# A change to a kernel

A Trainium2 kernel in raw Bass for eight cores. Each change is traced through the code before it is run; then its result is given, and at the end why.

## The inputs

From the reference program:

~~~python
D_MODEL = 1024
BATCH = 8
SEQ = 4096
DEPTH = 1
N_RET_HEADS = 4
RET_QK_DIM = 128
RET_V_DIM = 2 * RET_QK_DIM
RET_QK_W = N_RET_HEADS * RET_QK_DIM
RET_V_W = N_RET_HEADS * RET_V_DIM
CHUNK = 128
ROPE_BASE = 10000.0
POOL_WINDOWS = (2, 4, 8, 16)
POOL_GROUPS = len(POOL_WINDOWS)
POOL_GROUP_DIM = 128
POOL_W = POOL_GROUPS * POOL_GROUP_DIM
D_FF = 4 * D_MODEL
IN_COLS = 2 * RET_QK_W + 2 * RET_V_W + POOL_W + 2 * D_MODEL
EPS = 1e-6
def setup_inputs(seed: int = 0) -> dict:
    key = jax.random.key(seed)
    ks = jax.random.split(key, 16)
    L = DEPTH
    f32 = jnp.float32
    def nrm(k, shape, fan_in):
        return jax.random.normal(k, shape, f32) * (fan_in ** -0.5)
    def gain(k, shape):
        return 1.0 + 0.02 * jax.random.normal(k, shape, f32)
    return {
        "x": jax.random.normal(ks[0], (BATCH, SEQ, D_MODEL), f32),
        "ln_mix": gain(ks[1], (L, D_MODEL)),
        "w_in": nrm(ks[2], (L, D_MODEL, IN_COLS), D_MODEL),
        "b_gate": 0.02 * jax.random.normal(ks[3], (L, 2 * D_MODEL), f32),
        "gn_gain": gain(ks[4], (L, RET_V_W)),
        "w_ret_up": nrm(ks[5], (L, RET_V_W, D_MODEL), RET_V_W),
        "pool_w": nrm(ks[6], (L, POOL_GROUPS, POOL_GROUP_DIM, POOL_GROUP_DIM), POOL_GROUP_DIM),
        "pool_scale": gain(ks[7], (L, POOL_W)),
        "w_pool_up": nrm(ks[8], (L, POOL_W, D_MODEL), POOL_W),
        "w_o": nrm(ks[9], (L, D_MODEL, D_MODEL), D_MODEL),
        "ln_mlp": gain(ks[10], (L, D_MODEL)),
        "w_up": nrm(ks[11], (L, D_MODEL, D_FF), D_MODEL),
        "w_down": nrm(ks[12], (L, D_FF, D_MODEL), D_FF),
        "ln_final": gain(ks[13], (D_MODEL,)),
    }
~~~

## The kernel

This version passes the check below. Parts that the changes do not touch are left out, as marked.

~~~python
import numpy as np
import ml_dtypes
from contextlib import ExitStack
import concourse.bass as bass
import concourse.mybir as mybir
from concourse.bass_utils import run_bass_kernel_spmd
F32 = mybir.dt.float32
BF16 = mybir.dt.bfloat16
I32 = mybir.dt.int32
AF = mybir.ActivationFunctionType
ALU = mybir.AluOpType
D = 1024
SEQ = 4096
NB = 8
H = 4
DK = 128
DV = 256
TT = 1024
HT = TT // 2
NTB = TT // 128
NT = SEQ // TT
NCH = 32
NRING = 5
EPS = 1e-6
GAM = [1.0 - 2.0 ** (-5.0 - h) for h in range(H)]
MAGIC = 1597463007.0
C_G, C_Q, C_V0, C_K, C_V1, C_GA0, C_PU, C_GA1, C_RET0, C_POOL, C_RET1, C_WO = 0, 2, 3, 4, 5, 6, 7, 8, 11, 12, 13, 14
C_UP = (16, 18, 22, 26)
C_DN = (20, 24, 28, 30)
FFN = (("up", 0), ("up", 1), ("dn", 0), ("up", 2), ("dn", 1), ("up", 3), ("dn", 2), ("dn", 3))
def retention_steps():
    names = []
    for i in range(NTB + 2):
        if i < NTB:
            names.append(("dk", i))
        if 1 <= i <= NTB:
            names.append(("kv1", i - 1))
        if i < NTB:
            names.append(("sc", i))
        if 1 <= i <= NTB:
            names.append(("o", i - 1))
        if 2 <= i:
            names.append(("gt", i - 2))
        if i < NTB:
            names.append(("kv0", i))
    return names
STEPS = retention_steps()
K_STEPS = 7
GATE_ORDER = (("ga", 0, 0), ("ga", 0, 1), ("pu", 0, 0), ("ga", 1, 0), ("ga", 1, 1), ("pu", 0, 1),
              ("ga", 2, 0), ("ga", 2, 1), ("ga", 3, 0), ("ga", 3, 1))
def psum_groups():
    names = []
    main, small = [0], [0]
    def big(*name):
        names.append((name, main[0] % 4))
        main[0] += 1
    def little(*name):
        names.append((name, 4 + small[0] % 2))
        small[0] += 1
    def step(s, kind, i):
        if kind == "o":
            names.append((("o", s, i, 0), 6))
            names.append((("o", s, i, 1), 7))
        elif kind in ("kv0", "kv1"):
            little("kv", s, i, int(kind[2]))
        else:
            little(kind, s, i)
    def n1(s, tb):
        little("n1", s, tb)
    for s in range(NT):
        for i in range(2):
            for tb in range(NTB):
                if s == 0 and i == 0:
                    n1(0, tb)
                big("g", s, i, tb)
# ... lines 76 to 89 left out
        for kind, i, half in GATE_ORDER:
            for cb in range(4):
                big(kind, s, i, half, cb)
                step(s, *STEPS[n])
                n += 1
                if kind == "ga" and i == 3:
                    big("yp", s, half, cb)
        for half in range(2):
            for cb in range(8):
                big("ret", s, half, cb)
                big("pool", s, half, cb)
                if half == 0 and cb == 4:
                    step(s, *STEPS[n])
                    n += 1
# ... lines 104 to 109 left out
        for kind, u in FFN:
            if kind == "up":
                for half in range(2):
                    for n in range(8):
                        big("up", s, u, half, n)
                        if u == 0 and half == 0 and n in (0, 2):
                            little("n2", s, 6 + n // 2)
            else:
                for tb in range(NTB):
                    big("dn", s, u, tb, 0)
                    big("dn", s, u, tb, 1)
                    if s < NT - 1 and u in (1, 2) and tb % 2 == 1:
                        n1(s + 1, (u - 1) * 4 + tb // 2)
    used = [0] * 8
# ... lines 124 to 128 left out
def build_program():
    nc = bass.Bass("TRN2", target_bir_lowering=False, dynamic_dma_scratch_size=4096)
    x_d = nc.dram_tensor("x", [SEQ, D], F32, kind="ExternalInput").ap()
    wall_d = nc.dram_tensor("wall", [NCH, 128, 4096], F32, kind="ExternalInput").ap()
    cos_d = nc.dram_tensor("cosT", [SEQ, 64], F32, kind="ExternalInput").ap()
    sin_d = nc.dram_tensor("sinT", [SEQ, 64], F32, kind="ExternalInput").ap()
    cf_d = nc.dram_tensor("cf", [128, 240], F32, kind="ExternalInput").ap()
    rows_d = nc.dram_tensor("rows", [128, 3072], F32, kind="ExternalInput").ap()
    cb_d = nc.dram_tensor("cb", [128, 1152], BF16, kind="ExternalInput").ap()
    pw_d = nc.dram_tensor("pw", [128, 512], F32, kind="ExternalInput").ap()
    out_d = nc.dram_tensor("out", [SEQ, D], F32, kind="ExternalOutput").ap()
    with ExitStack() as es:
        def sb(name, shape, dt):
            return es.enter_context(nc.sbuf_tensor(name, shape, dt))
        def sem(name):
            return es.enter_context(nc.semaphore(name))
# ... lines 145 to 149 left out
        vzx = sb("vzx", [128, 8192], BF16)
        pbf = sb("pbf", [128, 4, TT], BF16)
        scr = sb("scr", [128, 2048], F32)
        xn = [sb("xn%d" % i, [128, D], BF16) for i in range(2)]
# ... lines 154 to 157 left out
        Sbf = [sb("Sbf%d" % i, [128, H, DV], BF16) for i in range(2)]
        uh = sb("uh", [128, 4, 528], F32)
        ptmp = [sb("ptmp%d" % i, [128, 528], F32) for i in range(2)]
        cst = sb("cst", [128, 2, NTB, 64], F32)
        cf = sb("cfs", [128, 240], F32)
        rows = [sb("rows%d" % i, [128, 1024], F32) for i in range(3)]
        cbt = sb("cbs", [128, 1152], BF16)
        pwb = sb("pwb", [128, 4, 128], BF16)
        stat = sb("stat", [128, 160], F32)
        ps = [es.enter_context(nc.psum_tensor("ps%d" % i, [128, 512], F32)) for i in range(8)]
        ps_full = [sem("ps_full%d" % i) for i in range(8)]
        ps_free = [sem("ps_free%d" % i) for i in range(8)]
        l_ring = [sem("l_ring%d" % i) for i in range(NRING)]
        l_x0 = [sem("l_x0_%d" % i) for i in range(NTB)]
        l_xin = [sem("l_xin%d" % i) for i in range(4)]
        l_res = [sem("l_res%d" % i) for i in range(NTB)]
        l_cos, l_sin = sem("l_cos"), sem("l_sin")
        l_cf, l_cb, l_pw = sem("l_cf"), sem("l_cb"), sem("l_pw")
        l_rows = [sem("l_rows%d" % i) for i in range(3)]
        st_out = sem("st_out")
        s_init = sem("s_init")
        s_sg = sem("s_sg")
        s_sq1, s_sq2, s_sqf = sem("s_sq1"), sem("s_sq2"), sem("s_sqf")
        s_rms1, s_rms2, s_rmsf = sem("s_rms1"), sem("s_rms2"), sem("s_rmsf")
        s_inv1, s_inv2, s_invf = sem("s_inv1"), sem("s_inv2"), sem("s_invf")
        s_xn1, s_xn2 = sem("s_xn1"), sem("s_xn2")
        s_rot = sem("s_rot")
        s_sbf = sem("s_sbf")
        s_gn, s_nmr, s_idn = sem("s_gn"), sem("s_nmr"), sem("s_idn")
        s_pl, s_pbf, s_carry = sem("s_pl"), sem("s_pbf"), sem("s_carry")
        s_mix = sem("s_mix")
        s_a2P, s_a2D = sem("s_a2P"), sem("s_a2D")
        s_fin = sem("s_fin")
        gate = [g[:, :].rearrange("p (b t) -> p b t", b=16) for g in gx]
        xr = [gx[tb // 4][:, (tb % 4) * 2048:(tb % 4 + 1) * 2048].bitcast(F32) for tb in range(NTB)]
        mixedT = hT
        sg = sgh[:, :].rearrange("p (b c) -> p b c", b=NTB)
        h2T = sgh[:, :].rearrange("p (k t) -> p k t", k=8)
        vv = mem[:, 0:8192].rearrange("p (b c) -> p b c", b=NTB)
        gatedT = mem[:, 0:8192].rearrange("p (b k t) -> p b k t", b=NTB, k=8)
        qT = mem[:, 8192:12288].rearrange("p (b h c) -> p b h c", b=NTB, h=H)
        krot = mem[:, 12288:16384].rearrange("p (b c) -> p b c", b=NTB)
        aT = [mem[:, i * 8192:(i + 1) * 8192].rearrange("p (n t) -> p n t", n=8) for i in range(2)]
        vz = vzx[:, :].rearrange("p (b c) -> p b c", b=NTB)
        xin = [vzx[:, i * 2048:(i + 1) * 2048].bitcast(F32) for i in range(4)]
        cmask = cf[:, 0:128]
        vzs = cf[:, 128:132]
        bgT = cf[:, 132:148]
        g_mix = cf[:, 148:156]
        g_pool = cf[:, 164:168]
        invcnt = cf[:, 176:240].rearrange("p (g j) -> p g j", g=4)
        gn_row, mlp_row, fin_row = rows
        ident = cbt[:, 0:128]
        diagq = cbt[:, 128:640].rearrange("p (h c) -> p h c", h=H)
        diagk = cbt[:, 640:1152].rearrange("p (h c) -> p h c", h=H)
        ssq = [stat[:, i * 8:(i + 1) * 8] for i in range(3)]
        rms = [stat[:, 24 + i * 8:32 + i * 8] for i in range(3)]
        inv = [stat[:, 48 + i * 8:56 + i * 8] for i in range(3)]
        bst = stat[:, 72:96].rearrange("p (h s) -> p h s", h=H)
        mv = stat[:, 96:104].rearrange("p (h s) -> p h s", h=H)
        nmr, gv, gy, gt, gh = (stat[:, 104 + 4 * i:108 + 4 * i] for i in range(5))
        fx = stat[:, 124:140]
        epsc = stat[:, 140:141]
        G = psum_groups()
        def bank(*name):
            return ps[G[name][0]]
        def full(*name):
            return ps_full[G[name][0]], G[name][1]
        def free(*name):
            return ps_free[G[name][0]], G[name][1]
        def x_block(s, tb):
            return x_d[s * TT + tb * 128:s * TT + (tb + 1) * 128, :]
        def x_src(s, tb):
            return xr[tb] if s == 0 else xin[tb % 4]
        def x_loaded(s, tb):
            return (l_x0[tb], 16) if s == 0 else (l_xin[tb % 4], 16 * (2 * (s - 1) + tb // 4 + 1))
        def last_group(p):
            s, c = divmod(p, NCH)
            if c < 2:
                return ("g", s, c, 7)
            if c < 11:
                return (("q", s, 7), ("v", s, 0, 7), ("k", s, 7), ("v", s, 1, 7), ("ga", s, 0, 1, 3), ("pu", s, 0, 1, 3),
                        ("ga", s, 1, 1, 3), ("ga", s, 2, 1, 3), ("ga", s, 3, 1, 3))[c - 2]
            if c < 16:
                return (("ret", s, 1, 3), ("pool", s, 1, 7), ("ret", s, 1, 7), ("wo", s, 7, 0), ("wo", s, 7, 1))[c - 11]
            kind, u = FFN[(c - 16) // 2]
            return (kind, s, u, 1, 3 + 4 * (c % 2)) if kind == "up" else (kind, s, u, 7, c % 2)
        def sync_program(sp):
            def load_angles(s):
                if s > 0:
                    sp.wait_ge(*free("k", s - 1, 7))
                sp.dma_start(out=cst[:, 0], in_=cos_d[s * TT:(s + 1) * TT, :].rearrange("(c p) f -> p c f", p=128)).then_inc(l_cos, 16)
                sp.dma_start(out=cst[:, 1], in_=sin_d[s * TT:(s + 1) * TT, :].rearrange("(c p) f -> p c f", p=128)).then_inc(l_sin, 16)
            def load_residual(s, half):
                sp.wait_ge(*free("pool", s, half, 7))
                for tb in range(4 * half, 4 * half + 4):
                    sp.dma_start(out=xr[tb], in_=x_block(s, tb)).then_inc(l_res[tb], 16)
            def load_next_x(s, tb):
                if tb >= 4:
                    sp.wait_ge(s_xn1, NTB * s + tb - 3)
                else:
                    sp.wait_ge(*full("kv", s - 1, 7, 1))
                sp.dma_start(out=xin[tb % 4], in_=x_block(s, tb)).then_inc(l_xin[tb % 4], 16)
            def load_row(i):
                sp.dma_start(out=rows[i][:], in_=rows_d[:, i * 1024:(i + 1) * 1024]).then_inc(l_rows[i], 16)
            def store_out(s, tb):
                sp.wait_ge(s_fin, NTB * s + tb + 1)
                sp.dma_start(out=out_d[s * TT + tb * 128:s * TT + (tb + 1) * 128, :], in_=xr[tb]).then_inc(st_out, 16)
# ... lines 266 to 286 left out
        def tensor_program(pe):
            def claim(*name):
                b, n = G[name]
                if n > 1:
                    pe.wait_ge(ps_free[b], n - 1)
                return ps[b]
            def weights(s, c):
                p = s * NCH + c
                pe.wait_ge(l_ring[p % NRING], 16 * (p // NRING + 1))
                return ring[p % NRING][:, :].rearrange("p (k c) -> p k c", k=4 if c == C_POOL else 8)
            def gemm(out, pairs, done):
                for i, (lhsT, rhs) in enumerate(pairs):
                    ins = pe.matmul(out, lhsT=lhsT, rhs=rhs, start=i == 0, stop=i == len(pairs) - 1)
                ins.then_inc(done, 1)
            def transposes(pb, src, done):
                pv = pb[:].bitcast(BF16).rearrange("p (k c) -> p k c", k=8)
                for kc in range(8):
                    ins = pe.transpose(out=pv[:, kc, :], in_=src[:, kc * 128:(kc + 1) * 128], identity=ident)
                ins.then_inc(done, 1)
            def norm1T(s, tb):
                pb = claim("n1", s, tb)
                pe.wait_ge(s_xn1, NTB * s + tb + 1)
                transposes(pb, xn[tb % 2], full("n1", s, tb)[0])
            def norm2T(s, tb):
                pb = claim("n2", s, tb)
                pe.wait_ge(s_xn2, NTB * s + tb + 1)
                transposes(pb, xn[tb % 2], full("n2", s, tb)[0])
            def rows(w, tb, *name):
                pb = claim(*name)
                gemm(pb[:], [(hT[:, kc, tb * 128:(tb + 1) * 128], w[:, kc, :]) for kc in range(8)], full(*name)[0])
            def cols(w, cb, src, half, *name):
                pb = claim(*name)
                gemm(pb[:], [(w[:, kc, cb * 128:(cb + 1) * 128], src[:, kc, half * HT:(half + 1) * HT]) for kc in range(8)], full(*name)[0])
            def diag_q(s, tb):
                pb = claim("dq", s, tb)
                pe.wait_ge(s_rot, 2 * NTB * s + tb + 1)
                for h in range(H):
                    ins = pe.matmul(pb[:, h * 128:(h + 1) * 128], lhsT=qrot[tb % 2][:, h * 128:(h + 1) * 128], rhs=diagq[:, h, :],
                                    start=True, stop=True)
                ins.then_inc(full("dq", s, tb)[0], 1)
            def step(s, kind, i):
                if kind == "dk":
                    pb = claim("dk", s, i)
                    pe.wait_ge(s_rot, 2 * NTB * s + NTB + i + 1)
                    for h in range(H):
                        ins = pe.matmul(pb[:, h * 128:(h + 1) * 128], lhsT=krot[:, i, h * 128:(h + 1) * 128], rhs=diagk[:, h, :],
                                        start=True, stop=True)
                    ins.then_inc(full("dk", s, i)[0], 1)
                elif kind == "sc":
                    pb = claim("sc", s, i)
                    pe.wait_ge(*free("dq", s, i))
                    pe.wait_ge(*free("dk", s, i))
                    for h in range(H):
                        ins = pe.matmul(pb[:, h * 128:(h + 1) * 128], lhsT=kT[i % 2][:, h, :], rhs=qT[:, i, h, :], start=True, stop=True)
                    ins.then_inc(full("sc", s, i)[0], 1)
                elif kind == "o":
                    for hp in range(2):
                        po = claim("o", s, i, hp)
                        if hp == 0:
                            pe.wait_ge(*free("sc", s, i))
                            if NTB * s + i > 0:
                                pe.wait_ge(s_sbf, NTB * s + i)
                        for hl in range(2):
                            h = hp * 2 + hl
                            o_ = po[:, hl * 256:(hl + 1) * 256]
                            pe.matmul(o_, lhsT=sT[i % 2][:, h, :], rhs=vv[:, i, h * 256:(h + 1) * 256], start=True, stop=False)
                            ins = pe.matmul(o_, lhsT=qT[:, i, h, :], rhs=Sbf[i % 2][:, h, :], start=False, stop=True)
                        ins.then_inc(full("o", s, i, hp)[0], 1)
                elif kind == "gt":
                    pb = claim("gt", s, i)
                    pe.wait_ge(*free("o", s, i, 1))
                    transposes(pb, sg[:, i, :], full("gt", s, i)[0])
                else:
                    hp = int(kind[2])
                    pk = claim("kv", s, i, hp)
                    pe.wait_ge(*free("v", s, 1, i))
                    for hl in range(2):
                        h = hp * 2 + hl
                        ins = pe.matmul(pk[:, hl * 256:(hl + 1) * 256], lhsT=krot[:, i, h * 128:(h + 1) * 128],
                                        rhs=vz[:, i, h * 256:(h + 1) * 256], start=True, stop=True)
                    ins.then_inc(full("kv", s, i, hp)[0], 1)
            pe.wait_ge(l_cb, 16)
            pe.wait_ge(s_init, 4)
            for s in range(NT):
                for i in range(2):
# ... lines 372 to 399 left out
                for kind, i, half in GATE_ORDER:
# ... lines 401 to 406 left out
                    for cb in range(4):
# ... lines 408 to 410 left out
                        if kind == "ga" and i == 3:
                            pb = claim("yp", s, half, cb)
                            if s == 0:
                                pe.wait_ge(l_pw, 16)
                            pe.wait_ge(s_pbf, 8 * s + 4 * half + cb + 1)
                            gemm(pb[:], [(pwb[:, cb, :], pbf[:, cb, half * HT:(half + 1) * HT])], full("yp", s, half, cb)[0])
                wret = [weights(s, C_RET0)]
                wpool = weights(s, C_POOL)
                for half in range(2):
                    for tb in range(4 * half, 4 * half + 4):
                        pe.wait_ge(*free("gt", s, tb))
                    for g in range(4):
                        pe.wait_ge(*free("yp", s, half, g))
# ... lines 424 to 444 left out
                for kind, u in FFN:
                    if kind == "up":
                        w = [weights(s, C_UP[u]), weights(s, C_UP[u] + 1)]
                        for half in range(2):
# ... lines 449 to 451 left out
                            for n in range(8):
                                cols(w[n // 4], n % 4, h2T, half, "up", s, u, half, n)
                                if u == 0 and half == 0 and n in (0, 2):
                                    norm2T(s, 6 + n // 2)
                    else:
                        w = [weights(s, C_DN[u]), weights(s, C_DN[u] + 1)]
                        for tb in range(NTB):
# ... lines 459 to 461 left out
                            for i in range(2):
                                pb = claim("dn", s, u, tb, i)
                                gemm(pb[:], [(aT[u % 2][:, kc, tb * 128:(tb + 1) * 128], w[i][:, kc, :]) for kc in range(8)],
                                     full("dn", s, u, tb, i)[0])
                            if s < NT - 1 and u in (1, 2) and tb % 2 == 1:
                                norm1T(s + 1, (u - 1) * 4 + tb // 2)
        def scalar_program(act):
            def rms_of(k, n, tb, src, s_sq, s_rms):
                act.activation(out=xn[tb % 2][:], in_=src, func=AF.Square, accum_out=ssq[k][:, tb:tb + 1]).then_inc(s_sq, 1)
                act.wait_ge(s_sq, n)
                act.activation(out=rms[k][:, tb:tb + 1], in_=ssq[k][:, tb:tb + 1], func=AF.Sqrt, scale=1.0 / D, bias=epsc).then_inc(s_rms, 1)
            def norm1_a(s, tb):
                act.wait_ge(*x_loaded(s, tb))
                if tb >= 2:
                    act.wait_ge(*full("n1", s, tb - 2))
                rms_of(0, NTB * s + tb + 1, tb, x_src(s, tb), s_sq1, s_rms1)
            def norm2_a(s, tb):
                act.wait_ge(*free("wo", s, tb, 1))
                if tb >= 2:
                    act.wait_ge(*full("n2", s, tb - 2))
                rms_of(1, NTB * s + tb + 1, tb, xr[tb], s_sq2, s_rms2)
            def final_a(s, tb):
                act.wait_ge(*free("dn", s, 3, tb, 1))
                rms_of(2, NTB * s + tb + 1, tb, xr[tb], s_sqf, s_rmsf)
            def evict(dst, src, *name, gain=1.0):
                act.wait_ge(*full(*name))
                act.activation(out=dst, in_=src, func=AF.Copy, scale=gain).then_inc(free(*name)[0], 1)
            def evictT(dst, *name):
                evict(dst, bank(*name)[:].bitcast(BF16).rearrange("p (k c) -> p k c", k=8), *name)
            def heads(*name):
                return bank(*name)[:].rearrange("p (h c) -> p h c", h=H)
            def values(s, i, tb):
                pb = bank("v", s, i, tb)
                act.wait_ge(*full("v", s, i, tb))
                act.activation(out=vv[:, tb, i * 512:(i + 1) * 512], in_=pb[:], func=AF.Copy)
                for hl in range(2):
                    h = 2 * i + hl
                    ins = act.activation(out=vz[:, tb, h * 256:(h + 1) * 256], in_=pb[:, hl * 256:(hl + 1) * 256], func=AF.Copy,
                                         scale=vzs[:, h:h + 1])
                ins.then_inc(free("v", s, i, tb)[0], 1)
            def state_copy(s, i):
                act.wait_ge(*free("kv", s, i, 1))
                act.activation(out=Sbf[(i + 1) % 2][:], in_=St[:], func=AF.Copy).then_inc(s_sbf, 1)
            def group_norm(s, i):
                act.wait_ge(s_nmr, NTB * s + i + 1)
                for h in range(H):
                    o_ = bank("o", s, i, h // 2)[:, (h % 2) * 256:(h % 2 + 1) * 256]
                    ins = act.activation(out=o_, in_=o_, func=AF.Identity, scale=gy[:, h:h + 1], bias=nmr[:, h:h + 1])
                ins.then_inc(s_idn, 1)
            def step(s, kind, i):
                if kind == "dk":
                    evict(kT[i % 2][:], heads("dk", s, i), "dk", s, i)
                    if i >= 2:
                        group_norm(s, i - 2)
                elif kind == "kv1":
                    if i == NTB - 1:
                        group_norm(s, NTB - 2)
                    state_copy(s, i)
                elif kind == "gt":
                    evictT(gatedT[:, i], "gt", s, i)
                    if i == NTB - 2:
                        group_norm(s, NTB - 1)
            act.wait_ge(s_init, 4)
            act.wait_ge(l_cf, 16)
            for s in range(NT):
                if s == 0:
                    for tb in range(NTB):
                        norm1_a(0, tb)
                for i in range(2):
                    for tb in range(NTB):
# ... lines 532 to 535 left out
                        act.activation(out=scr[:, (tb % 4) * 512:(tb % 4 + 1) * 512], in_=bank("g", s, i, tb)[:],
                                       func=AF.Silu).then_inc(free("g", s, i, tb)[0], 1)
                for tb in range(NTB):
                    values(s, 0, tb)
# ... lines 540 to 551 left out
                for kind, i, half in GATE_ORDER:
                    if kind == "pu" and 2 * s + half > 0:
                        act.wait_ge(s_carry, 2 * s + half)
                    for cb in range(4):
                        name = (kind, s, i, half, cb)
                        act.wait_ge(*full(*name))
                        if kind == "pu":
                            act.activation(out=uh[:, cb, 16:528], in_=bank(*name)[:], func=AF.Copy).then_inc(free(*name)[0], 1)
                        else:
                            blk = 4 * i + cb
                            act.activation(out=gate[half][:, blk, :], in_=bank(*name)[:], func=AF.Sigmoid,
                                           bias=bgT[:, blk:blk + 1]).then_inc(free(*name)[0], 1)
                        step(s, *STEPS[n])
                        n += 1
                        if kind == "ga" and i == 3:
                            evict(pbf[:, cb, half * HT:(half + 1) * HT], bank("yp", s, half, cb)[:], "yp", s, half, cb, gain=g_pool[:, cb:cb + 1])
                step(s, *STEPS[n])
                for tb in range(NTB):
                    norm2_a(s, tb)
                    if tb >= 3 and tb % 2 == 1:
                        evictT(h2T[:, :, (tb - 2) * 128:(tb - 1) * 128], "n2", s, tb - 2)
                for kind, u in FFN:
                    if kind == "up":
                        for half in range(2):
                            for n in range(8):
# ... lines 577 to 580 left out
                                act.activation(out=scr[:, (n % 4) * 512:(n % 4 + 1) * 512], in_=bank("up", s, u, half, n)[:],
                                               func=AF.Relu).then_inc(free("up", s, u, half, n)[0], 1)
                                if u == 0 and half == 0 and n == 2:
                                    evictT(h2T[:, :, 7 * 128:TT], "n2", s, 7)
                    else:
# ... lines 586 to 592 left out
        def vector_program(dve):
            def norm1_b(s, tb):
                n = NTB * s + tb + 1
                dve.wait_ge(s_rms1, n)
                dve.reciprocal(out=inv[0][:, tb:tb + 1], in_=rms[0][:, tb:tb + 1]).then_inc(s_inv1, 1)
                dve.wait_ge(s_inv1, n)
                dve.tensor_scalar(out=xn[tb % 2][:], in0=x_src(s, tb), scalar1=inv[0][:, tb:tb + 1], scalar2=None,
                                  op0=ALU.mult).then_inc(s_xn1, 1)
            def norm1_evict(s, tb):
                dve.wait_ge(*full("n1", s, tb))
                dve.tensor_tensor(out=hT[:, :, tb * 128:(tb + 1) * 128],
                                  in0=bank("n1", s, tb)[:].bitcast(BF16).rearrange("p (k c) -> p k c", k=8),
                                  in1=g_mix.unsqueeze(2).broadcast_to([128, 8, 128]), op=ALU.mult).then_inc(free("n1", s, tb)[0], 1)
            def gate_gain(s, i, tb):
                n = 16 * s + 8 * i + tb
                dve.wait_ge(*free("g", s, i, tb))
                if n == 0:
                    dve.wait_ge(l_rows[0], 16)
                dve.tensor_tensor(out=sg[:, tb, i * 512:(i + 1) * 512], in0=scr[:, (tb % 4) * 512:(tb % 4 + 1) * 512],
                                  in1=gn_row[:, i * 512:(i + 1) * 512], op=ALU.mult).then_inc(s_sg, 1)
            def norm2_b(s, tb):
                n = NTB * s + tb + 1
                dve.wait_ge(s_rms2, n)
                dve.reciprocal(out=inv[1][:, tb:tb + 1], in_=rms[1][:, tb:tb + 1]).then_inc(s_inv2, 1)
                dve.wait_ge(s_inv2, n)
                if n == 1:
                    dve.wait_ge(l_rows[1], 16)
                dve.scalar_tensor_tensor(out=xn[tb % 2][:], in0=xr[tb], scalar=inv[1][:, tb:tb + 1], in1=mlp_row[:], op0=ALU.mult,
                                         op1=ALU.mult).then_inc(s_xn2, 1)
            def final_b(s, tb):
                n = NTB * s + tb + 1
                dve.wait_ge(s_rmsf, n)
                dve.reciprocal(out=inv[2][:, tb:tb + 1], in_=rms[2][:, tb:tb + 1]).then_inc(s_invf, 1)
                dve.wait_ge(s_invf, n)
                if n == 1:
                    dve.wait_ge(l_rows[2], 16)
                dve.scalar_tensor_tensor(out=xr[tb], in0=xr[tb], scalar=inv[2][:, tb:tb + 1], in1=fin_row[:], op0=ALU.mult,
                                         op1=ALU.mult).then_inc(s_fin, 1)
            def evictT(dst, *name):
                dve.wait_ge(*full(*name))
                dve.tensor_copy(out=dst, in_=bank(*name)[:].bitcast(BF16).rearrange("p (k c) -> p k c", k=8)).then_inc(free(*name)[0], 1)
            def add_rows(tb, i, *name):
                x_ = xr[tb][:, i * 512:(i + 1) * 512]
                dve.wait_ge(*full(*name))
                dve.tensor_tensor(out=x_, in0=bank(*name)[:], in1=x_, op=ALU.add).then_inc(free(*name)[0], 1)
            def rotary(s, j, tb):
                n = 2 * NTB * s + NTB * j + tb
                name = ("qk"[j], s, tb)
                pb = bank(*name)
                pv = pb[:].rearrange("p (h t f) -> p h t f", h=H, t=2)
                t1 = scr[:, (tb % 2) * 1024:(tb % 2) * 1024 + 512].rearrange("p (h t f) -> p h t f", h=H, t=2)
                t2 = scr[:, (tb % 2) * 1024 + 512:(tb % 2) * 1024 + 1024].rearrange("p (h t f) -> p h t f", h=H, t=2)
                cosb = cst[:, 0, tb, :].unsqueeze(1).unsqueeze(1).broadcast_to([128, H, 2, 64])
                sinb = cst[:, 1, tb, :].unsqueeze(1).broadcast_to([128, H, 64])
                if n >= 2:
                    dve.wait_ge(s_rot, n - 1)
                if j == 0 and tb == 0:
                    dve.wait_ge(s_sg, 16 * (s + 1))
                    dve.wait_ge(l_cos, 16 * (s + 1))
                    dve.wait_ge(l_sin, 16 * (s + 1))
                dve.wait_ge(*full(*name))
                dve.tensor_tensor(out=t1, in0=pv, in1=cosb, op=ALU.mult)
                dve.tensor_tensor(out=t2[:, :, 0, :], in0=pv[:, :, 1, :], in1=sinb, op=ALU.mult)
                dve.tensor_tensor(out=t2[:, :, 1, :], in0=pv[:, :, 0, :], in1=sinb, op=ALU.mult).then_inc(free(*name)[0], 1)
            small = [0]
            def chain(ins):
                ins.then_inc(s_gn, 1)
                small[0] += 1
                dve.wait_ge(s_gn, small[0])
            def statistics(s, i):
                for h in range(H):
                    if h % 2 == 0:
                        dve.wait_ge(*full("o", s, i, h // 2))
                    ins = dve.bn_stats(out=bst[:, h, :], in_=bank("o", s, i, h // 2)[:, (h % 2) * 256:(h % 2 + 1) * 256])
                chain(ins)
                for h in range(H):
                    ins = dve.bn_aggr(out=mv[:, h, :], in_=bst[:, h, :])
                chain(ins)
                chain(dve.tensor_scalar(out=gv, in0=mv[:, :, 1], scalar1=EPS, scalar2=None, op0=ALU.add))
                chain(dve.tensor_single_scalar(out=gt.bitcast(I32), in_=gv.bitcast(I32), scalar=1, op=ALU.arith_shift_right))
                chain(dve.tensor_scalar(out=gy.bitcast(I32), in0=gt.bitcast(I32), scalar1=-1.0, scalar2=MAGIC, op0=ALU.mult, op1=ALU.add))
                chain(dve.tensor_scalar(out=gh, in0=gv, scalar1=-0.5, scalar2=None, op0=ALU.mult))
                for _ in range(2):
                    chain(dve.tensor_tensor(out=gt, in0=gy, in1=gy, op=ALU.mult))
                    chain(dve.scalar_tensor_tensor(out=gt, in0=gt, scalar=1.0, in1=gh, op0=ALU.mult, op1=ALU.mult))
                    chain(dve.scalar_tensor_tensor(out=gy, in0=gt, scalar=1.5, in1=gy, op0=ALU.add, op1=ALU.mult))
                dve.scalar_tensor_tensor(out=nmr, in0=mv[:, :, 0], scalar=-1.0, in1=gy, op0=ALU.mult, op1=ALU.mult).then_inc(s_nmr, 1)
            def swish(s, i):
                dve.wait_ge(s_idn, NTB * s + i + 1)
                for hp in range(2):
                    sg_ = sg[:, i, hp * 512:(hp + 1) * 512]
                    dve.tensor_tensor(out=sg_, in0=bank("o", s, i, hp)[:], in1=sg_, op=ALU.mult).then_inc(free("o", s, i, hp)[0], 1)
            def step(s, kind, i):
                if kind == "o":
                    statistics(s, i)
                elif kind == "sc":
                    dve.wait_ge(*full("sc", s, i))
                    dve.tensor_tensor(out=sT[i % 2][:], in0=bank("sc", s, i)[:].rearrange("p (h c) -> p h c", h=H),
                                      in1=cmask.unsqueeze(1).broadcast_to([128, H, 128]), op=ALU.mult).then_inc(free("sc", s, i)[0], 1)
                elif kind == "gt" and i == NTB - 2:
                    swish(s, NTB - 1)
                elif kind in ("kv0", "kv1"):
                    hp = int(kind[2])
                    if hp == 0 and NTB * s + i > 0:
                        dve.wait_ge(s_sbf, NTB * s + i)
                    dve.wait_ge(*full("kv", s, i, hp))
                    for hl in range(2):
                        h = 2 * hp + hl
                        ins = dve.scalar_tensor_tensor(out=St[:, h, :], in0=St[:, h, :], scalar=float(GAM[h] ** 128),
                                                       in1=bank("kv", s, i, hp)[:, hl * 256:(hl + 1) * 256], op0=ALU.mult, op1=ALU.add)
                    ins.then_inc(free("kv", s, i, hp)[0], 1)
                    if hp == 1 and i >= 1:
                        swish(s, i - 1)
            def mix(s, half, cb):
                n = 16 * s + 8 * half + cb
                m1 = scr[:, (cb % 2) * 1024:(cb % 2) * 1024 + 512]
                m2 = scr[:, (cb % 2) * 1024 + 512:(cb % 2) * 1024 + 1024]
                if n >= 2:
                    dve.wait_ge(s_mix, n - 1)
                dve.wait_ge(*full("ret", s, half, cb))
                dve.tensor_tensor(out=m1, in0=bank("ret", s, half, cb)[:], in1=gate[half][:, cb, :], op=ALU.mult).then_inc(free("ret", s, half, cb)[0], 1)
                dve.wait_ge(*full("pool", s, half, cb))
                dve.tensor_tensor(out=m2, in0=bank("pool", s, half, cb)[:], in1=gate[half][:, 8 + cb, :],
                                  op=ALU.mult).then_inc(free("pool", s, half, cb)[0], 1)
            dve.memset(St[:], 0.0).then_inc(s_init, 1)
            dve.memset(Sbf[0][:], 0.0).then_inc(s_init, 1)
            dve.memset(uh[:], 0.0).then_inc(s_init, 1)
            dve.memset(epsc, EPS).then_inc(s_init, 1)
            dve.wait_ge(l_cf, 16)
            for s in range(NT):
                if s == 0:
                    for tb in range(NTB):
                        norm1_b(0, tb)
                        if tb >= 1:
                            norm1_evict(0, tb - 1)
                    norm1_evict(0, NTB - 1)
                for i in range(2):
                    for tb in range(NTB):
                        gate_gain(s, i, tb)
                for tb in range(NTB):
                    rotary(s, 0, tb)
                n = 0
                for tb in range(NTB):
                    rotary(s, 1, tb)
                    if tb >= 1:
                        step(s, *STEPS[n])
                        n += 1
# ... lines 740 to 748 left out
                for tb in range(NTB):
# ... lines 750 to 752 left out
                    if tb >= 1:
                        norm2_b(s, tb - 1)
                    if tb >= 2 and tb % 2 == 0:
                        evictT(h2T[:, :, (tb - 2) * 128:(tb - 1) * 128], "n2", s, tb - 2)
                norm2_b(s, NTB - 1)
                evictT(h2T[:, :, 768:896], "n2", s, 6)
                for kind, u in FFN:
                    if kind == "up":
                        for half in range(2):
                            for n in (1, 3, 5, 7):
                                rt = scr[:, (n % 4) * 512:(n % 4 + 1) * 512]
                                dve.wait_ge(*free("up", s, u, half, n))
                                dve.tensor_tensor(out=aT[u % 2][:, n, half * HT:(half + 1) * HT], in0=rt, in1=rt, op=ALU.mult).then_inc(s_a2D, 1)
                    else:
                        for tb in range(NTB):
                            if s < NT - 1 and u in (1, 2):
                                b = (u - 1) * 4 + tb // 2
                                if tb % 2 == 0:
                                    norm1_b(s + 1, b)
                            add_rows(tb, 0, "dn", s, u, tb, 0)
                            add_rows(tb, 1, "dn", s, u, tb, 1)
                            if s < NT - 1 and u in (1, 2) and tb % 2 == 1:
                                norm1_evict(s + 1, b)
                            if u == 3 and tb >= 1:
                                final_b(s, tb - 1)
                final_b(s, NTB - 1)
        def gpsimd_program(pool):
            small = [0]
            def chain(ins):
                ins.then_inc(s_pl, 1)
                small[0] += 1
                pool.wait_ge(s_pl, small[0])
            def rotary(s, j, tb):
                t1 = scr[:, (tb % 2) * 1024:(tb % 2) * 1024 + 512].rearrange("p (h t f) -> p h t f", h=H, t=2)
                t2 = scr[:, (tb % 2) * 1024 + 512:(tb % 2) * 1024 + 1024].rearrange("p (h t f) -> p h t f", h=H, t=2)
                dst = qrot[tb % 2][:] if j == 0 else krot[:, tb, :]
                dv = dst.rearrange("p (h t f) -> p h t f", h=H, t=2)
                if j == 0 and tb >= 2:
                    pool.wait_ge(*full("dq", s, tb - 2))
                pool.wait_ge(*free("qk"[j], s, tb))
                pool.tensor_tensor(out=dv[:, :, 0, :], in0=t1[:, :, 0, :], in1=t2[:, :, 0, :], op=ALU.subtract)
                pool.tensor_tensor(out=dv[:, :, 1, :], in0=t1[:, :, 1, :], in1=t2[:, :, 1, :], op=ALU.add).then_inc(s_rot, 1)
            def pooling(s, half):
                for g in range(4):
                    src = uh[:, g, :]
                    dst_ = pbf[:, g, half * HT:(half + 1) * HT]
                    pool.wait_ge(*free("pu", s, 0, half, g))
                    for lv in range(g + 1):
                        sh = 1 << lv
                        lo = 2 * sh - 1
                        dst = ptmp[lv % 2]
                        chain(pool.tensor_tensor(out=dst[:, lo:528], in0=src[:, lo:528], in1=src[:, lo - sh:528 - sh], op=ALU.add))
                        src = dst
                    other = ptmp[(g + 1) % 2]
                    iw = invcnt[:, g, 15:16].broadcast_to([128, 512])
                    chain(pool.tensor_tensor(out=other[:, 16:528], in0=src[:, 16:528], in1=iw, op=ALU.mult))
                    ins = pool.tensor_tensor(out=dst_, in0=other[:, 16:528], in1=uh[:, g, 16:528], op=ALU.subtract)
                    if s == 0 and half == 0:
                        chain(ins)
                        chain(pool.tensor_tensor(out=fx, in0=src[:, 16:32], in1=invcnt[:, g, :], op=ALU.mult))
                        ins = pool.tensor_tensor(out=pbf[:, g, 0:16], in0=fx, in1=uh[:, g, 16:32], op=ALU.subtract)
                    ins.then_inc(s_pbf, 1)
                    pool.wait_ge(s_pbf, 8 * s + 4 * half + g + 1)
                pool.tensor_copy(out=uh[:, :, 0:16], in_=uh[:, :, 512:528]).then_inc(s_carry, 1)
            def mix(s, half, cb):
                m1 = scr[:, (cb % 2) * 1024:(cb % 2) * 1024 + 512]
                m2 = scr[:, (cb % 2) * 1024 + 512:(cb % 2) * 1024 + 1024]
                pool.wait_ge(*free("pool", s, half, cb))
                pool.tensor_tensor(out=mixedT[:, cb, half * HT:(half + 1) * HT], in0=m1, in1=m2, op=ALU.add).then_inc(s_mix, 1)
            def load(s, *chunks):
                for c in chunks:
                    p = s * NCH + c
                    if p >= NT * NCH:
                        continue
                    if p >= NRING:
                        pool.wait_ge(*full(*last_group(p - NRING)))
                    pool.dma_start(out=ring[p % NRING][:], in_=wall_d[p % NCH]).then_inc(l_ring[p % NRING], 16)
            load(0, 0, 1, 2)
            pool.dma_start(out=pwb[:].rearrange("p g d -> p (g d)"), in_=pw_d).then_inc(l_pw, 16)
            load(0, 3, 4)
            pool.wait_ge(l_cf, 16)
            for s in range(NT):
                load(s, 5, 6)
                for j in range(2):
                    for tb in range(NTB):
                        rotary(s, j, tb)
                    load(s, 7 + 2 * j, 8 + 2 * j)
                load(s, 11)
                pooling(s, 0)
                load(s, 13, 12)
                pooling(s, 1)
                load(s, 14, 15)
                for half in range(2):
                    for cb in range(8):
                        mix(s, half, cb)
                        if half == 1 and cb == 3:
                            load(s, 16)
                load(s, 17, 18, 19, 20)
                c = 21
                for kind, u in FFN:
                    if kind == "dn":
                        load(s, c, c + 1)
                        c += 2
                        continue
                    for half in range(2):
                        for n in (0, 2, 4, 6):
                            rt = scr[:, (n % 4) * 512:(n % 4 + 1) * 512]
                            pool.wait_ge(*free("up", s, u, half, n))
                            pool.tensor_tensor(out=aT[u % 2][:, n, half * HT:(half + 1) * HT], in0=rt, in1=rt, op=ALU.mult).then_inc(s_a2P, 1)
                            if half == 1 and n == 2:
                                load(s, c)
                    load(s, c + 1)
                    c += 2
        with nc.Block() as block:
            @block.tensor
            def _(pe):
                tensor_program(pe)
            @block.scalar
            def _(act):
                scalar_program(act)
            @block.vector
            def _(dve):
                vector_program(dve)
            @block.gpsimd
            def _(pool):
                gpsimd_program(pool)
            @block.sync
            def _(sp):
                sync_program(sp)
    return nc
def _host_consts():
    pos = np.arange(SEQ, dtype=np.float32)
    inv_freq = (10000.0 ** (-np.arange(64, dtype=np.float32) * 2.0 / 128.0)).astype(np.float32)
    ang = (pos[:, None] * inv_freq[None, :]).astype(np.float32)
    cosT = np.cos(ang.astype(np.float64)).astype(np.float32)
    sinT = np.sin(ang.astype(np.float64)).astype(np.float32)
# ... lines 889 to 901 left out
    def rows8(w):
        return np.ascontiguousarray(w.reshape(8, 128, 512).transpose(1, 0, 2)).reshape(128, 4096)
    def win(j):
        return rows8(w_in[0][:, j * 512:(j + 1) * 512])
# ... lines 906 to 930 left out
def kernel(x, ln_mix, w_in, b_gate, gn_gain, w_ret_up, pool_w, pool_scale, w_pool_up, w_o, ln_mlp,
           w_up, w_down, ln_final):
    x = np.asarray(x, dtype=np.float32)
    shared = _prep(x, ln_mix, w_in, b_gate, gn_gain, w_ret_up, pool_w, pool_scale, w_pool_up, w_o, ln_mlp,
                   w_up, w_down, ln_final)
    nc = build_program()
    in_maps = [dict(x=np.ascontiguousarray(x[b]), **shared) for b in range(NB)]
    res = run_bass_kernel_spmd(nc, in_maps, core_ids=list(range(NB)))
    return np.stack([np.asarray(r["out"], dtype=np.float32) for r in res.results], axis=0)
~~~

## The check

Each version is built for the chip and then run in the instruction-level simulator with its race detector on. The run must end, and the outputs must be finite and agree with the reference within bounds. A version can fail by a data race, a semaphore race, a deadlock, NaN or inf, wrong values, a read of memory that it has not written, or a refusal by the build. The simulator fills memory that was never written with NaN and refuses most reads of bytes that still belong to an earlier tile.

## Change 1, to the kernel above

~~~diff
--- before.py
+++ after.py
@@ -23,7 +23,6 @@
 NRING = 5
 EPS = 1e-6
 GAM = [1.0 - 2.0 ** (-5.0 - h) for h in range(H)]
-MAGIC = 1597463007.0
 C_G, C_Q, C_V0, C_K, C_V1, C_GA0, C_PU, C_GA1, C_RET0, C_POOL, C_RET1, C_WO = 0, 2, 3, 4, 5, 6, 7, 8, 11, 12, 13, 14
 C_UP = (16, 18, 22, 26)
 C_DN = (20, 24, 28, 30)
@@ -183,7 +182,7 @@
         s_xn1, s_xn2 = sem("s_xn1"), sem("s_xn2")
         s_rot = sem("s_rot")
         s_sbf = sem("s_sbf")
-        s_gn, s_nmr, s_idn = sem("s_gn"), sem("s_nmr"), sem("s_idn")
+        s_gn, s_agg, s_rstd, s_nmr, s_idn = sem("s_gn"), sem("s_agg"), sem("s_rstd"), sem("s_nmr"), sem("s_idn")
         s_pl, s_pbf, s_carry = sem("s_pl"), sem("s_pbf"), sem("s_carry")
         s_mix = sem("s_mix")
         s_a2P, s_a2D = sem("s_a2P"), sem("s_a2D")
@@ -215,7 +214,8 @@
         inv = [stat[:, 48 + i * 8:56 + i * 8] for i in range(3)]
         bst = stat[:, 72:96].rearrange("p (h s) -> p h s", h=H)
         mv = stat[:, 96:104].rearrange("p (h s) -> p h s", h=H)
-        nmr, gv, gy, gt, gh = (stat[:, 104 + 4 * i:108 + 4 * i] for i in range(5))
+        nmr, rstd, gv = stat[:, 104:108], stat[:, 108:112], stat[:, 112:116]
+        mhalf = stat[:, 141:142]
         fx = stat[:, 124:140]
         epsc = stat[:, 140:141]
         G = psum_groups()
@@ -506,7 +506,7 @@
                 act.wait_ge(s_nmr, NTB * s + i + 1)
                 for h in range(H):
                     o_ = bank("o", s, i, h // 2)[:, (h % 2) * 256:(h % 2 + 1) * 256]
-                    ins = act.activation(out=o_, in_=o_, func=AF.Identity, scale=gy[:, h:h + 1], bias=nmr[:, h:h + 1])
+                    ins = act.activation(out=o_, in_=o_, func=AF.Identity, scale=rstd[:, h:h + 1], bias=nmr[:, h:h + 1])
                 ins.then_inc(s_idn, 1)
             def step(s, kind, i):
                 if kind == "dk":
@@ -665,18 +665,11 @@
                         dve.wait_ge(*full("o", s, i, h // 2))
                     ins = dve.bn_stats(out=bst[:, h, :], in_=bank("o", s, i, h // 2)[:, (h % 2) * 256:(h % 2 + 1) * 256])
                 chain(ins)
+                if NTB * s + i > 0:
+                    dve.wait_ge(s_nmr, NTB * s + i)
                 for h in range(H):
                     ins = dve.bn_aggr(out=mv[:, h, :], in_=bst[:, h, :])
-                chain(ins)
-                chain(dve.tensor_scalar(out=gv, in0=mv[:, :, 1], scalar1=EPS, scalar2=None, op0=ALU.add))
-                chain(dve.tensor_single_scalar(out=gt.bitcast(I32), in_=gv.bitcast(I32), scalar=1, op=ALU.arith_shift_right))
-                chain(dve.tensor_scalar(out=gy.bitcast(I32), in0=gt.bitcast(I32), scalar1=-1.0, scalar2=MAGIC, op0=ALU.mult, op1=ALU.add))
-                chain(dve.tensor_scalar(out=gh, in0=gv, scalar1=-0.5, scalar2=None, op0=ALU.mult))
-                for _ in range(2):
-                    chain(dve.tensor_tensor(out=gt, in0=gy, in1=gy, op=ALU.mult))
-                    chain(dve.scalar_tensor_tensor(out=gt, in0=gt, scalar=1.0, in1=gh, op0=ALU.mult, op1=ALU.mult))
-                    chain(dve.scalar_tensor_tensor(out=gy, in0=gt, scalar=1.5, in1=gy, op0=ALU.add, op1=ALU.mult))
-                dve.scalar_tensor_tensor(out=nmr, in0=mv[:, :, 0], scalar=-1.0, in1=gy, op0=ALU.mult, op1=ALU.mult).then_inc(s_nmr, 1)
+                ins.then_inc(s_agg, 1)
             def swish(s, i):
                 dve.wait_ge(s_idn, NTB * s + i + 1)
                 for hp in range(2):
@@ -718,6 +711,7 @@
             dve.memset(Sbf[0][:], 0.0).then_inc(s_init, 1)
             dve.memset(uh[:], 0.0).then_inc(s_init, 1)
             dve.memset(epsc, EPS).then_inc(s_init, 1)
+            dve.memset(mhalf, -0.5).then_inc(s_init, 1)
             dve.wait_ge(l_cf, 16)
             for s in range(NT):
                 if s == 0:
@@ -792,28 +786,36 @@
                 pool.wait_ge(*free("qk"[j], s, tb))
                 pool.tensor_tensor(out=dv[:, :, 0, :], in0=t1[:, :, 0, :], in1=t2[:, :, 0, :], op=ALU.subtract)
                 pool.tensor_tensor(out=dv[:, :, 1, :], in0=t1[:, :, 1, :], in1=t2[:, :, 1, :], op=ALU.add).then_inc(s_rot, 1)
-            def pooling(s, half):
-                for g in range(4):
-                    src = uh[:, g, :]
-                    dst_ = pbf[:, g, half * HT:(half + 1) * HT]
-                    pool.wait_ge(*free("pu", s, 0, half, g))
-                    for lv in range(g + 1):
-                        sh = 1 << lv
-                        lo = 2 * sh - 1
-                        dst = ptmp[lv % 2]
-                        chain(pool.tensor_tensor(out=dst[:, lo:528], in0=src[:, lo:528], in1=src[:, lo - sh:528 - sh], op=ALU.add))
-                        src = dst
-                    other = ptmp[(g + 1) % 2]
-                    iw = invcnt[:, g, 15:16].broadcast_to([128, 512])
-                    chain(pool.tensor_tensor(out=other[:, 16:528], in0=src[:, 16:528], in1=iw, op=ALU.mult))
-                    ins = pool.tensor_tensor(out=dst_, in0=other[:, 16:528], in1=uh[:, g, 16:528], op=ALU.subtract)
-                    if s == 0 and half == 0:
-                        chain(ins)
-                        chain(pool.tensor_tensor(out=fx, in0=src[:, 16:32], in1=invcnt[:, g, :], op=ALU.mult))
-                        ins = pool.tensor_tensor(out=pbf[:, g, 0:16], in0=fx, in1=uh[:, g, 16:32], op=ALU.subtract)
-                    ins.then_inc(s_pbf, 1)
-                    pool.wait_ge(s_pbf, 8 * s + 4 * half + g + 1)
-                pool.tensor_copy(out=uh[:, :, 0:16], in_=uh[:, :, 512:528]).then_inc(s_carry, 1)
+            def group_rstd(s, i):
+                n = NTB * s + i
+                if n > 0:
+                    pool.wait_ge(s_idn, n)
+                pool.wait_ge(s_agg, n + 1)
+                pool.tensor_scalar(out=gv, in0=mv[:, :, 1], scalar1=EPS, scalar2=None, op0=ALU.add).then_inc(s_rstd, 1)
+                pool.wait_ge(s_rstd, 2 * n + 1)
+                pool.tensor_tensor(out=rstd, in0=gv, in1=mhalf.broadcast_to([128, H]), op=ALU.pow).then_inc(s_rstd, 1)
+                pool.wait_ge(s_rstd, 2 * n + 2)
+                pool.scalar_tensor_tensor(out=nmr, in0=mv[:, :, 0], scalar=-1.0, in1=rstd, op0=ALU.mult, op1=ALU.mult).then_inc(s_nmr, 1)
+            def pooling(s, half, g):
+                src = uh[:, g, :]
+                dst_ = pbf[:, g, half * HT:(half + 1) * HT]
+                pool.wait_ge(*free("pu", s, 0, half, g))
+                for lv in range(g + 1):
+                    sh = 1 << lv
+                    lo = 2 * sh - 1
+                    dst = ptmp[lv % 2]
+                    chain(pool.tensor_tensor(out=dst[:, lo:528], in0=src[:, lo:528], in1=src[:, lo - sh:528 - sh], op=ALU.add))
+                    src = dst
+                ins = pool.scalar_tensor_tensor(out=dst_, in0=src[:, 16:528], scalar=0.5 ** (g + 1), in1=uh[:, g, 16:528],
+                                                op0=ALU.mult, op1=ALU.subtract)
+                if s == 0 and half == 0:
+                    chain(ins)
+                    chain(pool.tensor_tensor(out=fx, in0=src[:, 16:32], in1=invcnt[:, g, :], op=ALU.mult))
+                    ins = pool.tensor_tensor(out=pbf[:, g, 0:16], in0=fx, in1=uh[:, g, 16:32], op=ALU.subtract)
+                ins.then_inc(s_pbf, 1)
+                pool.wait_ge(s_pbf, 8 * s + 4 * half + g + 1)
+                if g == 3:
+                    pool.tensor_copy(out=uh[:, :, 0:16], in_=uh[:, :, 512:528]).then_inc(s_carry, 1)
             def mix(s, half, cb):
                 m1 = scr[:, (cb % 2) * 1024:(cb % 2) * 1024 + 512]
                 m2 = scr[:, (cb % 2) * 1024 + 512:(cb % 2) * 1024 + 1024]
@@ -831,17 +833,34 @@
             pool.dma_start(out=pwb[:].rearrange("p g d -> p (g d)"), in_=pw_d).then_inc(l_pw, 16)
             load(0, 3, 4)
             pool.wait_ge(l_cf, 16)
+            pool.wait_ge(s_init, 5)
             for s in range(NT):
                 load(s, 5, 6)
                 for j in range(2):
                     for tb in range(NTB):
                         rotary(s, j, tb)
                     load(s, 7 + 2 * j, 8 + 2 * j)
+                group_rstd(s, 0)
+                group_rstd(s, 1)
                 load(s, 11)
-                pooling(s, 0)
-                load(s, 13, 12)
-                pooling(s, 1)
-                load(s, 14, 15)
+                pooling(s, 0, 0)
+                group_rstd(s, 2)
+                pooling(s, 0, 1)
+                pooling(s, 0, 2)
+                group_rstd(s, 3)
+                pooling(s, 0, 3)
+                load(s, 13)
+                pooling(s, 1, 0)
+                group_rstd(s, 4)
+                pooling(s, 1, 1)
+                load(s, 12)
+                pooling(s, 1, 2)
+                group_rstd(s, 5)
+                pooling(s, 1, 3)
+                load(s, 14)
+                group_rstd(s, 6)
+                load(s, 15)
+                group_rstd(s, 7)
                 for half in range(2):
                     for cb in range(8):
                         mix(s, half, cb)
~~~

### Trace

1. The diff, hunk by hunk.
   - `MAGIC` is deleted.
   - Semaphores `s_agg` and `s_rstd` are added.
   - `stat` views: `nmr` 104:108, `rstd` 108:112 and `gv` 112:116 are kept or new, `mhalf` is 141:142; `gy`, `gt` and `gh` go.
   - ACT `group_norm` takes `scale=rstd`.
   - DVE `statistics` stops after `bn_aggr`, with a new `s_nmr` wait before it and `s_agg` after it.
   - DVE gets a fifth init memset.
   - Pool gains `group_rstd`. `pooling` takes one `g` and fuses the scale and subtract into one `scalar_tensor_tensor`.
   - Pool's main program waits `s_init` 5 and interleaves `group_rstd`, `pooling` and loads.

2. Names and bytes. `fx` is 124:140, `epsc` 140:141, `mhalf` 141:142, inside 160 columns, with no overlap. The name `gt` is left only as a step-kind string; the printed uses of `gy`, `gh` and `MAGIC` are all removed. `mhalf` is written by the fifth memset, and Pool waits `s_init` 5 before any read. PE and ACT still wait for 4. Can the fifth increment stand in for an earlier one? The five come from one engine, and the PSUM page of the Trainium skill says VectorE's queue is strict FIFO, so the fourth is `epsc`. Closed.

3. `mv` across engines. DVE writes it with four `bn_aggr`, and the last increments `s_agg`. Pool waits `s_agg >= n+1`, reads `mv[:, :, 1]`, and later `mv[:, :, 0]` in the op that increments `s_nmr`. DVE's next `bn_aggr` waits `s_nmr >= NTB*s+i`. For n=0 no wait is needed; for n=1 the wait is 1; for n=31 it is 31. Each covers Pool's final read. Closed.

4. `bst` reuse. The chain after `bn_aggr` is gone, so can the next `bn_stats` overwrite `bst` early? STEPS puts `("o", i-1)` in round i and `("kv1", i)` in round i+1 before `("o", i)`. `kv1` runs `swish(s, i-1)`, which waits `s_idn >= NTB*s+i`; that follows ACT's `group_norm(i-1)`, which follows `s_nmr`, which follows `s_agg`. From i=7 to the next s, `("gt", 6)` runs `swish(s, 7)`. Closed.

5. `rstd`, `nmr`, `gv`. Pool waits `s_idn >= n` before overwriting, so ACT's previous `group_norm` has finished. Inside Pool, add to pow is gated by `s_rstd >= 2n+1` and pow to the last op by `2n+2`. For n=0 that is 1 and 2, for n=17 it is 35 and 36, for n=31 it is 63 and 64. Only Pool increments it. ACT waits `s_nmr >= n+1`, which comes after both `rstd` and `nmr`. Closed.

6. PSUM banks 6 and 7. DVE no longer stalls while Pool computes, so could it touch an `o` bank beside ACT's in-place write? DVE touches them only in `statistics` and `swish`; the first is behind `chain(ins)` before `s_agg`, the second behind `s_idn`. The steps between use `little` banks 4 and 5. Closed.

7. `pooling`. At g=2, levels write `ptmp[0]`, `ptmp[1]`, `ptmp[0]`, each chained. The fused op reads `src[:, 16:528]`, computing (src × 0.125) − uh. Powers 0.5, 0.25, 0.125 and 0.0625 match windows 2, 4, 8 and 16. For s=0 half=0, `chain(ins)` orders the overwrite of `pbf[:, g, 0:16]`. The `s_pbf` wait, values 1..8 for s=0, then protects `ptmp` from the next g. The carry copy runs at g=3 after that wait, and ACT waits `s_carry` before refilling. Closed.

8. Deadlock: index the steps. Round 0 is steps 0..2, round 1 is 3..7, round i from 2 to 7 is 8+6(i−2) onward, round 8 is 44..46, and 47 is `gt7`. Thus o0=6, o1=11, o2=17, o3=23, o4=29, o5=35, o6=41, o7=45. Gate groups carry steps 7..46: ga0 7..14, pu half 0 15..18, ga1 19..26, pu half 1 27..30, ga2 31..38, ga3 39..46. ACT's `group_norm(i)` falls at dk(i+2): steps 8, 14, 20, 26, 32, 38, then 44 and 46. The omitted PE and DVE lines are not guessed at; the group order and printed counts (7+40+1=48) fix this numbering.

9. First trips. `group_rstd(0)` needs `statistics(0)` at step 6, after the k rotaries that Pool has finished; loads 9 and 10 wait for k7 and v1,7. `group_rstd(1)` needs `s_idn` 1 (ACT step 8, using `s_nmr` 1) and `s_agg` 2 (step 11), both in ga0, whose chunk 6 is loaded. `load(s, 11)` waits full ga(0,1,3), before step 14. `gt0` at step 12 needs `swish(0)` at step 9, already enabled. No cycle.

10. Middle trips. `group_rstd(2)` needs step 14 on ACT (`s_nmr` 2, done) and o2 at 17, in pu half 0, which needs no pooling result of the same s. `group_rstd(3)` needs 20 and 23, in ga1 on chunk 8. The carry then comes from `pooling(0,3)`, and pu half 1 first needs it at step 27, later than 23. `load(13)` waits ga(1,1,3), reached after step 25. `group_rstd(4)` needs 26 and 29, the second inside pu half 1, with the carry already given. `load(12)` waits pu(0,1,3) full, reached after step 29. No cycle.

11. Last trips. `group_rstd(5)` needs 32 and 35, in ga2. `pooling(1,3)` then gives `s_pbf` 8s+8, first needed by `yp` half 1 cb 3 after step 46. `load(14)` waits ga(2,1,3), after step 37. `group_rstd(6)` needs 38 and 41; `yp` half 0 has `s_pbf` 4. `load(15)` waits ga(3,1,3), after step 45; `swish(6)` at step 44 needs `s_idn` 7, from ACT step 44 with `s_nmr` 7. `group_rstd(7)` then needs `s_agg` 8 from step 45 and serves step 46. For s=1, `group_rstd(0)` waits `s_idn` 8, met at step 46 of s=0. No cycle.

12. Operand legality. All new Pool operands are SBUF: `stat`, `uh`, `ptmp`, `pbf`. `mhalf.broadcast_to([128, H])` repeats a source with a form already used for `cf`. Whether Pool accepts `ALU.pow` in `tensor_tensor`, and `scalar_tensor_tensor` at all, is open: the Trainium skill does not say. The old code used only `tensor_tensor`, `tensor_copy` and DMA on Pool, so those two forms and `tensor_scalar` are untested there. This does not close and remains a real chance of a build refusal.

13. Values. gv is variance plus EPS, positive, so the power −0.5 is finite and more exact than two Newton steps; `nmr` is −mean × `rstd` as before.

14. Weighing. Ordering, reuse and progress all close. The riskiest new access is DVE's `bn_aggr` over `mv` while Pool reads it, closed by `dve.wait_ge(s_nmr, NTB * s + i)`. The one remaining doubt is a build refusal of the new Pool instructions, which nothing printed establishes. The forecast is a pass, with refusal as the main alternative.

Verdict before the run: it passes the check (chance of passing: 64 in 100).

### Result

The version was refused by the build.

~~~text
ValueError: I-17463: Engine Pool is invalid for TensorScalarPtr instruction. Must be DVE. A scalar_tensor_tensor runs only on the Vector engine (DVE), and the compiler refuses the program. Use nc.vector.scalar_tensor_tensor
  line 895, in build_program: @block.gpsimd
  line 897, in _: gpsimd_program(pool)
  line 843, in gpsimd_program: group_rstd(s, 0)
  line 798, in group_rstd: pool.scalar_tensor_tensor(out=nmr, in0=mv[:, :, 0], scalar=-1.0, in1=rstd, op0=ALU.mult, op1=ALU.mult).then_inc(s_nmr, 1)
~~~

## Trying a fix

Step 12 left this open: the builder refuses `scalar_tensor_tensor` on Pool, here at line 798, the `nmr` product in `group_rstd`. The fused scale-and-subtract in `pooling` is the same slip. Each needs two Pool instructions with a semaphore wait between them, as `tensor_scalar` and `tensor_tensor`.

~~~diff
--- before.py
+++ after.py
@@ -793,8 +793,9 @@
                 pool.wait_ge(s_agg, n + 1)
                 pool.tensor_scalar(out=gv, in0=mv[:, :, 1], scalar1=EPS, scalar2=None, op0=ALU.add).then_inc(s_rstd, 1)
-                pool.wait_ge(s_rstd, 2 * n + 1)
+                pool.tensor_scalar(out=nmr, in0=mv[:, :, 0], scalar1=-1.0, scalar2=None, op0=ALU.mult).then_inc(s_rstd, 1)
+                pool.wait_ge(s_rstd, 3 * n + 2)
                 pool.tensor_tensor(out=rstd, in0=gv, in1=mhalf.broadcast_to([128, H]), op=ALU.pow).then_inc(s_rstd, 1)
-                pool.wait_ge(s_rstd, 2 * n + 2)
-                pool.scalar_tensor_tensor(out=nmr, in0=mv[:, :, 0], scalar=-1.0, in1=rstd, op0=ALU.mult, op1=ALU.mult).then_inc(s_nmr, 1)
+                pool.wait_ge(s_rstd, 3 * n + 3)
+                pool.tensor_tensor(out=nmr, in0=nmr, in1=rstd, op=ALU.mult).then_inc(s_nmr, 1)
             def pooling(s, half, g):
                 src = uh[:, g, :]
@@ -807,6 +808,7 @@
                     chain(pool.tensor_tensor(out=dst[:, lo:528], in0=src[:, lo:528], in1=src[:, lo - sh:528 - sh], op=ALU.add))
                     src = dst
-                ins = pool.scalar_tensor_tensor(out=dst_, in0=src[:, 16:528], scalar=0.5 ** (g + 1), in1=uh[:, g, 16:528],
-                                                op0=ALU.mult, op1=ALU.subtract)
+                other = ptmp[(g + 1) % 2]
+                chain(pool.tensor_scalar(out=other[:, 16:528], in0=src[:, 16:528], scalar1=0.5 ** (g + 1), scalar2=None, op0=ALU.mult))
+                ins = pool.tensor_tensor(out=dst_, in0=other[:, 16:528], in1=uh[:, g, 16:528], op=ALU.subtract)
                 if s == 0 and half == 0:
                     chain(ins)
~~~

No `scalar_tensor_tensor` stays on Pool. `s_rstd` now rises three per block, matching the waits 3n+2 and 3n+3, and `s_idn` guards the earlier write of `nmr`. `other` is the `ptmp` that `src` does not use. The build had passed `tensor_scalar` and the `ALU.pow` line before it stopped, but a later stage may still refuse `ALU.pow` on Pool. That is the main risk, and a pass is likelier. Chance of passing: 82 in 100.

The patched version passed the check.

The run confirms that the check accepts this version, though it was not run on a chip. The patch cures the fault and gives up the fusion in `pooling` and `group_rstd`: each now issues one more Pool instruction, and `pooling` one more chained wait. "Each needs two Pool instructions" is too strong, since the `nmr` product could return to `dve`, as in the base kernel. No run tested the two hunks apart.

## Why change 1 failed

The rule is the message's own: a `scalar_tensor_tensor` runs only on the Vector engine. Before the change the printed code kept to it: `nmr` was computed from `dve`, and `pooling` spelled its scale and subtract as two `tensor_tensor` lines on Pool. The change moved the first form and fused the second.

On a chip. The build refuses this version, so no program exists and nothing reaches a chip.

The trace in hindsight. Step 12 reached the place but stopped there: "Whether Pool accepts `ALU.pow` in `tensor_tensor`, and `scalar_tensor_tensor` at all, is open". Step 14 then forecast a pass. It put all the new Pool instructions together as one doubt, though the printed code gave a reason to doubt `scalar_tensor_tensor` in particular.

The printed code gave a warning: in the base kernel every printed `scalar_tensor_tensor` is issued from `dve`, and Pool did the scale and subtract in two lines. That is evidence, not proof. The Vector engine page of the Trainium skill names `scalar_tensor_tensor` among that engine's instructions.

The other doubts in step 12 close the other way: the patched version keeps `pool.tensor_scalar` and the `ALU.pow` line on Pool, and it passed. Steps 8 to 11 hold with it.

To carry over. When a change moves an instruction from `dve` to `pool`, check that the instruction form exists on Pool before tracing its semaphores; `scalar_tensor_tensor` is Vector only, while `tensor_scalar` and `tensor_tensor` were accepted on Pool here.
